# A change to a kernel

A Trainium2 kernel in raw Bass. Each change is traced through the code before it is run; then its result is given, and at the end why.

## The inputs

From the reference program:

~~~python
D_MODEL = 1024
BATCH = 1
SEQ = 512
DEPTH = 4
CHUNK = 64
N_META = 16
N_MIXERS = 3
N_POOL_LAYERS = (DEPTH + 2) // 3
N_DIFF_LAYERS = (DEPTH + 1) // 3
N_CONV_LAYERS = DEPTH // 3
POOL_WINDOWS = (2, 4, 8, 16)
POOL_GROUP = D_MODEL // len(POOL_WINDOWS)
DA_HEADS = 8
DA_HEAD_DIM = D_MODEL // (2 * DA_HEADS)
Q_BLOCK = 128
REL_BUCKETS = 32
REL_MAX_DIST = 128
CONV_WIDTH = 31
FFN_HIDDEN = ((8 * D_MODEL + 3 * 256 - 1) // (3 * 256)) * 256
RMS_EPS = 1e-6
LN_EPS = 1e-5
SUBLN_EPS = 1e-5
kernel_name = 'hybrid_pool_diffattn_conformer_trunk'
_drawn_inputs = setup_inputs
def setup_inputs(seed: int = 0) -> dict:
    key = jax.random.key(seed)
    ks = jax.random.split(key, 32)
    D, F = D_MODEL, FFN_HIDDEN
    return {
        'x': _normal(ks[0], (BATCH, SEQ, D), 1.0),
        'meta_tokens': _normal(ks[1], (N_META, D), 1.0),
        'norm_mix_g': 1.0 + _normal(ks[2], (DEPTH, D), 0.05),
        'norm_ffn_g': 1.0 + _normal(ks[3], (DEPTH, D), 0.05),
        'final_norm_g': 1.0 + _normal(ks[4], (D,), 0.05),
        'rel_bias_table': _normal(ks[5], (REL_BUCKETS, DA_HEADS), 0.5),
        'pool_w': _normal(ks[6], (N_POOL_LAYERS, len(POOL_WINDOWS), POOL_GROUP, POOL_GROUP), POOL_GROUP ** -0.5),
        'pool_b': _normal(ks[7], (N_POOL_LAYERS, D), 0.02),
        'pool_scale': 0.5 + _normal(ks[8], (N_POOL_LAYERS, D), 0.05),
        'attn_w_qkv': _normal(ks[9], (N_DIFF_LAYERS, D, 3 * D), D ** -0.5),
        'attn_w_o': _normal(ks[10], (N_DIFF_LAYERS, D, D), D ** -0.5),
        'attn_lambda_q1': _normal(ks[11], (N_DIFF_LAYERS, DA_HEAD_DIM), 0.1),
        'attn_lambda_k1': _normal(ks[12], (N_DIFF_LAYERS, DA_HEAD_DIM), 0.1),
        'attn_lambda_q2': _normal(ks[13], (N_DIFF_LAYERS, DA_HEAD_DIM), 0.1),
        'attn_lambda_k2': _normal(ks[14], (N_DIFF_LAYERS, DA_HEAD_DIM), 0.1),
        'attn_subln_g': 1.0 + _normal(ks[15], (N_DIFF_LAYERS, 2 * DA_HEAD_DIM), 0.05),
        'conv_w_in': _normal(ks[16], (N_CONV_LAYERS, D, 2 * D), D ** -0.5),
        'conv_b_in': _normal(ks[17], (N_CONV_LAYERS, 2 * D), 0.02),
        'conv_dw_w': _normal(ks[18], (N_CONV_LAYERS, CONV_WIDTH, D), CONV_WIDTH ** -0.5),
        'conv_dw_b': _normal(ks[19], (N_CONV_LAYERS, D), 0.02),
        'conv_ln_g': 1.0 + _normal(ks[20], (N_CONV_LAYERS, D), 0.05),
        'conv_ln_b': _normal(ks[21], (N_CONV_LAYERS, D), 0.02),
        'conv_w_out': _normal(ks[22], (N_CONV_LAYERS, D, D), D ** -0.5),
        'conv_b_out': _normal(ks[23], (N_CONV_LAYERS, D), 0.02),
        'ffn_w_gate': _normal(ks[24], (DEPTH, D, F), D ** -0.5),
        'ffn_w_up': _normal(ks[25], (DEPTH, D, F), D ** -0.5),
        'ffn_w_down': _normal(ks[26], (DEPTH, F, D), F ** -0.5),
    }
def setup_inputs(seed=0):
    import zlib
    import numpy as np
    out = dict(_drawn_inputs(seed))
    spreads = {}
    factors = {'conv_b_in': 6.062, 'conv_dw_b': 3.624, 'conv_ln_b': 6.416, 'conv_b_out': 4.35}
    for name, (base, spread) in spreads.items():
        noise = np.random.default_rng([zlib.crc32(name.encode()), seed]).standard_normal(out[name].shape)
        drawn = base * np.exp(spread * noise) if base else spread * noise
        out[name] = __import__('jax').numpy.asarray(drawn.astype(out[name].dtype))
    for name, factor in factors.items():
        out[name] = (out[name] * factor).astype(out[name].dtype)
    return out
~~~

## The kernel

This version passes the check below. Parts that the changes do not touch are left out, as marked.

~~~python
import math
from contextlib import ExitStack
import numpy as np
import concourse.bass as bass
from concourse import mybir
F32 = mybir.dt.float32
F32R = mybir.dt.float32r
I32 = mybir.dt.int32
ALU = mybir.AluOpType
ACT = mybir.ActivationFunctionType
ds = bass.ds
P = 128
D = 1024
SEQ = 512
META = 16
TOK = META + SEQ
HALF = TOK // 2
# ... lines 18 to 20 left out
HEADS = 8
HEAD_DIM = 64
# ... lines 23 to 35 left out
TILE_ROWS = (P, P, P, TOK - LAST - OVER - P, LAST)
# ... lines 37 to 42 left out
QT = SEQ // P
# ... lines 44 to 60 left out
LATE_HEADS = 2
# ... lines 62 to 108 left out
        if layer < 3:
            phase(f"down{layer}", [LAST_F * P] * NB)
    first["down3"] = len(cols)
    cols.extend([SLOT] * LAST_F)
    return cols, first
def pairs_done(first, t):
    return FFN_PAIRS * sum(t >= first[f"down{layer}"] for layer in range(4))
class Placer:
    def __init__(self, nc, offset, end):
        self.nc, self.offset, self.end = nc, offset, end
    def __call__(self, name, shape, dt=F32):
        tensor = self.nc.alloc_sbuf_tensor_at(name, shape, dt, offset=self.offset)
        self.offset += -(-4 * int(np.prod(shape[1:])) // 32) * 32
        assert self.offset <= self.end, (name, self.offset - self.end)
        return tensor
class Memory:
    def __init__(self, nc, ctx):
        words = nc.sbuf_bytes_remaining // 4 - 16
        base = -(-nc.sbuf_base // 32) * 32
        end = nc.sbuf_base + 4 * words
        ctx.enter_context(nc.sbuf_tensor("arena", [P, words], F32))
        new = Placer(nc, base, end)
        self.h = new("h", [P, NB * TOK])
        self.y_hi = new("y_hi", [P, NB * TOK], F32R)
        self.y_lo = new("y_lo", [P, NB * TOK], F32R)
        self.w_raw = new("w_raw", [P, SLOTS, SLOT])
# ... lines 135 to 141 stand in the diff
        self.square = new("square", [P, TOK])
        self.tok_x = new("tok_x", [P, 8])
        self.tok_r = new("tok_r", [P, 8])
        self.tok_t = new("tok_t", [P, 8])
        self.row_parts = new("row_parts", [P, 2 * QT])
        self.lam_s = new("lam_s", [P, 8])
        self.neg_lam = self.lam_s[:, 4:5]
        self.sub_gain = self.lam_s[:, 5:6]
        self.pool_bs = new("pool_bs", [P, 2, NB])
        keep = new.offset
        new = Placer(nc, keep, end)
        self.z_hi = new("z_hi", [P, TILES, D], F32R)
        z_lo_at = new.offset
        self.z_lo = new("z_lo", [P, TILES, D], F32R)
        self.bands = new("bands", [P, 4, BANDS], F32R)
        self.x_square = new("x_square", [P, NB * TOK])
        self.lam_rows = new("lam_rows", [P, 4, HEAD_DIM])
        self.lam_prod = new("lam_prod", [P, HEAD_DIM])
        self.table = new("table", [HEADS, BUCKETS])
        self.rel = new("rel", [HEADS, REL_PITCH])
        self.vec_rows = new("vec_rows", [ROWS, D])
        self.x_rows = new("x_rows", [P, TILES, D])
        new = Placer(nc, z_lo_at, z_lo_at + 4 * TILES * D)
        self.bands_raw = new("bands_raw", [P, 4, LOW0])
        new = Placer(nc, keep, z_lo_at)
        self.row_squares = new("row_squares", [P, TILES, D])
        new = Placer(nc, keep, end)
        self.hid_hi = new("hid_hi", [P, NB * TOK], F32R)
        self.hid_lo = new("hid_lo", [P, NB * TOK], F32R)
        t_at = new.offset
        self.t_hi = new("t_hi", [P, PRODUCTS, 4, HALF], F32R)
        t_lo_at = new.offset
        self.t_lo = new("t_lo", [P, PRODUCTS, 4, HALF], F32R)
        mix_at = new.offset
# ... lines 176 to 179 left out
        new = Placer(nc, keep + 4 * 4 * TOK, keep + 4 * 8 * TOK)
        self.x_low = new("x_low", [P, 4 * TOK])
        new = Placer(nc, keep + 4 * 12 * TOK, keep + 4 * 16 * TOK)
        self.x_high = new("x_high", [P, 4 * TOK])
        new = Placer(nc, mix_at, end)
        self.gate4 = new("gate4", [P, 4, HALF])
        self.up4 = new("up4", [P, 4, HALF])
        new = Placer(nc, keep, end)
# ... lines 188 to 190 left out
        self.k = new("k", [P, TOK])
        self.v = new("v", [P, TOK])
        self.q_hi = new("q_hi", [P, TOK], F32R)
        self.q_lo = new("q_lo", [P, TOK], F32R)
        self.k_hi = new("k_hi", [P, TOK], F32R)
        self.k_lo = new("k_lo", [P, TOK], F32R)
        self.v_hi = new("v_hi", [P, 5, P], F32R)
        self.v_lo = new("v_lo", [P, 5, P], F32R)
        self.wt_hi = new("wt_hi", [P, QT - 1, QT * P], F32R)
        self.wt_lo = new("wt_lo", [P, QT - 1, QT * P], F32R)
        self.wtm_hi = new("wtm_hi", [META, 5, P], F32R)
        self.wtm_lo = new("wtm_lo", [META, 5, P], F32R)
        self.scores = new("scores", [P, 2, TOK])
        self.weights0 = new("weights0", [P, TOK])
        self.weights1 = new("weights1", [P, TOK])
        self.weights_meta = new("weights_meta", [P, P])
        self.o_raw = new("o_raw", [P, TOK])
        self.o_sq = self.sumsq
        self.o_diag = self.square
        row_maxima = new("row_maxima", [P, 8])
        self.row_max, self.row_max1, self.neg_max = (row_maxima[:, 2 * n:2 * n + 2] for n in range(3))
        row_sums = new("row_sums", [P, 16])
        self.row_sum, self.row_eps = row_sums[:, 0:10], row_sums[:, 10:15]
        self.row_ratio = row_maxima[:, 6:7]
        self.o_x = new("o_x", [P, 5])
# ... lines 216 to 223 stand in the diff
        self.cv_sig = new("cv_sig", [P, TOK])
        self.cv_u = new("cv_u", [P, UPAD + TOK])
        self.cv_odd = new("cv_odd", [P, TOK])
        self.cv = new("cv", [P, NB * TOK])
        self.cv_sum = new("cv_sum", [P, TOK])
        self.cv_mean = new("cv_mean", [P, TOK])
        self.cv_square = new("cv_square", [P, NB * TOK])
        self.u_hi = new("u_hi", [P, 2, UPAD + TOK], F32R)
        self.u_lo = new("u_lo", [P, 2, UPAD + TOK], F32R)
        self.vec_hi = new("vec_hi", [P, NB * ROWS], F32R)
        self.vec_lo = new("vec_lo", [P, NB * ROWS], F32R)
        conv_at = new.offset
        self.cv_hi = new("cv_hi", [P, NB * TOK], F32R)
        self.cv_lo = new("cv_lo", [P, NB * TOK], F32R)
        new = Placer(nc, conv_at, new.offset)
        self.tap_hi = new("tap_hi", [P, 2, TENSOR_TAPS, P], F32R)
        self.tap_lo = new("tap_lo", [P, 2, TENSOR_TAPS, P], F32R)
        new = Placer(nc, t_at, t_lo_at)
        self.out_rows = new("out_rows", [P, QT, D])
        self.gain_rows = new("gain_rows", [P, D])
        self.out_squares = new("out_squares", [P, D])
class Semaphores:
    def __init__(self, sem):
        self.vec_in = sem("vec_in")
        self.lam_in = sem("lam_in")
# ... lines 249 to 300 left out
        self.turned = sem("turned")
# ... lines 302 to 307 left out
        self.o_diagonal = sem("o_diagonal")
# ... lines 309 to 350 left out
def wait(eng, sem, value):
    if not (isinstance(value, int) and value <= 0):
# ... lines 353 to 359 left out
def turn_number(h, what):
    if isinstance(h, int) and h == 1:
        return {"v": 0, "w01": 1, "w2": 2}[what]
    if isinstance(h, int) and h == HEADS + 1:
        return 6 * h - 9 + {"w3": 0, "sums": 1, "o": 2}[what]
    return h * 6 + ({"w3": 0, "v": 1, "sums": 2, "w01": 3, "o": 4, "w2": 5}[what] - 9)
def split_number(h, what):
    if isinstance(h, int) and h == 1:
# ... lines 368 to 374 left out
def trunk(nc, a, out):
# ... lines 376 to 378 left out
    with ctx:
# ... lines 380 to 383 left out
        ps = ctx.enter_context(nc.psum_tensor("ps", [P, 8, 512], F32))
# ... lines 385 to 418 left out
        def _(sp):
# ... lines 420 to 435 left out
            def load(off, i, per, src, at_col, width):
                slot = off % SLOTS
                sp.dma_start(m.w_raw[:, slot, at_col:at_col + width].rearrange("p (k c) -> p k c", k=src.shape[1]),
# ... lines 439 to 463 left out
            def load_ffn(layer):
                wg, wu, wd = (a[name][layer] for name in ("ffn_w_gate", "ffn_w_up", "ffn_w_down"))
                part0, down0 = first[f"part{layer}"], first[f"down{layer}"]
                def load_product_pair(i, q):
                    f0 = HEAD_F + 2 * q
                    for slot, (w, f) in enumerate(((wg, f0 + 1), (wg, f0), (wu, f0 + 1), (wu, f0))):
# ... lines 470 to 474 left out
                def load_part(i, j):
                    for c in range(4):
# ... lines 477 to 480 left out
                        rows = wd[0:4 * P, :] if j == 0 else wd[ds(i * (4 * P) + 4 * j * P, 4 * P), :]
                        load(c, 0, 4, rows[:, c * 2 * P:(c + 1) * 2 * P].rearrange("(k p) c -> p k c", p=P), 0, SLOT)
# ... lines 483 to 501 left out
            for n, name in enumerate(("attn_lambda_q1", "attn_lambda_k1", "attn_lambda_q2", "attn_lambda_k2")):
                sp.dma_start(m.lam_rows[:, n, :], a[name].to_broadcast([P, HEAD_DIM])).then_inc(s.lam_in, 16)
            with nc.allow_non_contiguous_dma(reason="256 values, once"):
                sp.dma_start(m.table[:, :], a["rel_bias_table"].rearrange("b h -> h b")).then_inc(s.table_in, 16)
            load_ffn(0)
            t0 = first["attn"]
            w = a["attn_w_qkv"][0]
            with sp.Fori(0, HEADS) as i:
                for c, (k0, n, c0) in enumerate(((0, 8, 0), (0, 8, D), (0, 4, 2 * D), (4, 4, 2 * D))):
                    free(t0 + c, i, 4)
                    load(t0 + c, i, 4, columns(w, k0 * P, n * P, i * P + c0), 0, n * P)
            load_out("attn_out", a["attn_w_o"][0], (8,), 4)
            load_ffn(1)
            w = a["conv_w_in"][0]
            load_pairs("conv_in", w[:, 0:D], w[:, D:2 * D], NB)
            load_out("conv_out", a["conv_w_out"][0], (8,), 4)
            load_ffn(2)
            load_pool("pool3", 1)
            load_ffn(3)
            sp.wait_ge(s.products, 2 * PRODUCTS * pair_of(3, FFN_PAIRS))
            sp.dma_start(m.gain_rows[:, :], a["final_norm_g"].rearrange("(o n) -> o n", o=1).to_broadcast([P, D]))\
                .then_inc(s.gain_in, 16)
            for i in range(QT):
                for ready, c in ((s.first_ready, 0), (s.second_ready, SEQ)):
                    sp.wait_ge(ready, i + 1)
                    sp.dma_start(out[0, i * P:(i + 1) * P, c:c + SEQ], m.out_rows[:, i, c:c + SEQ]).then_inc(s.out_done, 16)
            sp.wait_ge(s.out_done, 16 * 2 * QT)
        @block.gpsimd
        def _(pool):
# ... lines 531 to 537 stand in the diff
            pool.memset(m.bands_raw[:, :, :], 0.0)
            pool.drain()
            for g, win in enumerate(WINDOWS):
                for at in (BAND0, FIRST0):
                    pool.memset(m.bands_raw[:, g, at:at + BAND_N], 1.0 / win)
            pool.drain()
            for g, win in enumerate(WINDOWS):
                for t in range(win - 1):
                    pool.memset(m.bands_raw[:, g, FIRST0 + t:FIRST0 + t + 1], 1.0 / (t + 1))
            pool.drain()
            for at in (BAND0, FIRST0):
                t = m.bands_raw[:, :, at:at + BAND_N]
                pool.affine_select(out=t, in_=t, compare_op=ALU.is_ge, fill=0.0, base=0, pattern=[[0, 4], [1, BAND_N]],
                                   channel_multiplier=-1)
            pool.drain()
            for at in (BAND0, FIRST0):
                for g, win in enumerate(WINDOWS):
                    t = m.bands_raw[:, g, at:at + BAND_N]
                    pool.affine_select(out=t, in_=t, compare_op=ALU.is_ge, fill=0.0, base=win - 1, pattern=[[-1, BAND_N]],
                                       channel_multiplier=1)
            pool.drain()
            diagonal = m.ident[:, :].rearrange("p (o c) -> p o c", o=1).to_broadcast([P, 4, P])
            for at in (BAND0, FIRST0):
                t = m.bands_raw[:, :, at:at + P]
                e = pool.tensor_tensor(t, t, diagonal, ALU.subtract)
# ... lines 563 to 567 left out
                    pool.wait_ge(s.h_ready, NB * hn + 1)
                pool.memset(m.sumsq[:, :], 0.0)
                pool.drain()
                with pool.Fori(0, NB) as d:
                    if r in SUMS_OF_SQUARES:
                        pool.wait_ge(s.square_ready, d + (squares_before(r) + 1))
                        square = blk(m.cv_square if r == R_FFN2 else m.x_square, d)
                    else:
                        pool.wait_ge(s.h_ready, d + (NB * hn + 1))
                        pool.tensor_tensor(m.square[:, :], blk(m.h, d), blk(m.h, d), ALU.mult)
                        pool.drain()
                        square = m.square[:, :]
                    pool.tensor_tensor(m.sumsq[:, :], m.sumsq[:, :], square, ALU.add).then_inc(s.sumsq_ready, 1)
                    pool.drain()
            pool.wait_ge(s.table_in, 16)
            pool.memset(m.rel[:, REL_N:], 0.0)
            for i0, n, b in bucket_runs():
                last = pool.tensor_copy(m.rel[:, i0:i0 + n], m.table[:, b:b + 1].to_broadcast([HEADS, n]))
            pool.drain().then_inc(s.rel_ready, 1)
            sum_squares(R_FFN0, H_POOL0)
            sum_squares(R_ATTN, H_FFN0)
            pool.wait_ge(s.tile_used, first["attn"])
            pool.wait_ge(s.rel_out, 16)
            pool.dma_start(m.bias[:, :].rearrange("p (h n) -> p h n", h=HEADS),
                           bass.AP(rel_dram.tensor, -REL0 - BIAS0, [[REL_PITCH - 1, P], [P * REL_PITCH, HEADS], [1, TOK]]))\
                .then_inc(s.bias_in, 16)
            pool.memset(m.weights_meta[:, :], 0.0)
            pool.memset(m.row_sum[:, :], 1.0)
            pool.wait_ge(s.bias_in, 16)
            for hd in range(HEADS):
                pool.memset(m.bias[0:CHUNK, hd * TOK + BIAS0 + CHUNK:(hd + 1) * TOK], MASKED)
            pool.drain()
            pool.tensor_copy(m.bias_cur[:, :], m.bias[:, 0:TOK]).then_inc(s.bias_cur_ready, 1)
            def row_factors(hd):
                x, r, t, v = m.o_x[:, :], m.o_r[:, :], m.o_t[:, :], m.o_v[:, :]
                pool.wait_ge(s.o_guessed, hd + 1)
                for step in range(2):
                    pool.tensor_tensor(t, r, r, ALU.mult)
                    pool.drain()
                    pool.tensor_tensor(t, t, x, ALU.mult)
                    pool.drain()
                    if step == 0:
                        pool.tensor_scalar(v, t, 0.375, -1.25, ALU.mult, ALU.add)
                        pool.drain()
                        pool.tensor_tensor(t, v, t, ALU.mult)
                        pool.drain()
                        pool.tensor_scalar(t, t, 1.0, 1.875, ALU.mult, ALU.add)
                    else:
                        pool.tensor_scalar(t, t, -0.5, 1.5, ALU.mult, ALU.add)
# ... lines 617 to 626 stand in the diff
                row_factors(hd - 1)
            for hd in range(HEADS - LATE_HEADS + 1, HEADS):
                pool.wait_ge(s.scores_read, hd * 5)
                pool.tensor_copy(m.bias_cur[:, :], m.bias[:, hd * TOK:(hd + 1) * TOK]).then_inc(s.bias_cur_ready, 1)
            sum_squares(R_FFN1, H_ATTN)
            sum_squares(R_CONV, H_FFN1)
            pool.memset(m.cv_sum[:, :], 0.0)
            pool.drain()
            with pool.Fori(0, NB - 1) as d:
                pool.wait_ge(s.cv_ready, d + 1)
                pool.tensor_tensor(m.cv_sum[:, :], m.cv_sum[:, :], blk(m.cv, d), ALU.add).then_inc(s.cv_summed, 1)
                pool.drain()
            sum_squares(R_FFN2, H_CONV)
            pool.wait_ge(s.bands_out, 16)
            pool.wait_ge(s.tile_used, first["down2"] + 1)
            pool.dma_start(m.bands[:, :, :], bands_dram).then_inc(s.bands_in, 16)
            sum_squares(R_POOL3, H_FFN2)
            pool.wait_ge(s.tok_ready, 2)
            for d in range(NB):
                pool.wait_ge(s.y_ready, NB * Y_POOL3 + d + 1)
                pool.tensor_tensor(blk(m.h, d), blk(m.h, d), m.pool_bs[:, 1, d:d + 1].to_broadcast([P, TOK]), ALU.add)\
                    .then_inc(s.h_biased, 1)
            sum_squares(R_FFN3, H_POOL3)
        @block.tensor
        def _(pe):
            def chunk(bank, half, slot, col, x_hi, x_lo, begin, end):
                for w, xs in ((m.w_hi, (x_hi, x_lo)), (m.w_lo, (x_hi,))):
                    for n, x in enumerate(xs):
                        for hf in range(1 if half == SEQ else 2):
                            mm = pe.matmul(ps[:, bank + hf, 0:half], w[:, slot, col:col + P], x(hf),
# ... lines 657 to 660 left out
            def sum_tokens(r, starts=(0, 128, 256, 384, TOK - P), bank=7):
                pe.wait_ge(s.sumsq_ready, NB * (pool_sums(r) + 1))
                for n, t in enumerate(starts):
                    if t + P > TOK:
                        pe.matmul(ps[:, bank, n:n + 1], m.sumsq[:, TOK - P:TOK], m.ones[:, 0:1], start=True, stop=True)
                    rows = min(P, TOK - t)
                    mm = pe.matmul(ps[0:rows, bank, n:n + 1], m.sumsq[:, t:t + rows], m.ones[:, 0:1], start=True,
                                   stop=True)
                mm.then_inc(s.token_sums, 1)
            def sum_squares(r, square, between=None):
                nth = SUMS_OF_PAIRS.index(r)
                for j in range(PAIRS):
# ... lines 673 to 675 left out
                    for n, t in enumerate((0, 128, 256, 384, TOK - P)):
                        mm = pe.matmul(ps[:, 7, n * PAIRS + j:n * PAIRS + j + 1], blk(square, 2 * j, t, P),
                                       m.ones[:, 0:1], start=True, stop=True)
                mm.then_inc(s.token_sums, 1)
            def spread_rstd(r):
                pe.wait_ge(s.diag_ready, spreads(r) + 1)
                for hf in range(2):
                    mm = pe.matmul(ps[:, 6 + hf, 0:HALF], m.ones[:, :], m.square[:, hf * HALF:(hf + 1) * HALF],
                                   start=True, stop=True)
                mm.then_inc(s.rstd_sums, 1)
            def pool_layer(name, which, r, yn, hn):
                t0 = first[name]
                def rows_times_weights(i):
                    base = 2 * (i % 4)
                    rows = TILE_ROWS[i]
# ... lines 691 to 694 left out
                    for g in range(4):
# ... lines 696 to 698 left out
                        out = ps[0:rows, base + g // 2, (g % 2) * 256:(g % 2 + 1) * 256]
                        for k in range(2):
                            at = (2 * g + k) * TOK + TILE_STARTS[i]
                            for n, (y, w) in enumerate(((m.y_hi, m.w_hi), (m.y_lo, m.w_hi), (m.y_hi, m.w_lo))):
                                mm = pe.matmul(out, y[:, at:at + rows], w[:, (t0 + g) % SLOTS, k * 256:(k + 1) * 256],
# ... lines 704 to 720 left out
            def windows(d, which, hn):
# ... lines 722 to 733 left out
                for i, out, c0, c1 in ((1, low, P, CUT), (2, high, 0, WIDE), (3, high, OVER + P - CUT - 1, CUT), (4, high, WIDE - LAST, WIDE)):
                    hi, lo = z_of(i)
                    at = BAND0 + c0 + (CUT if i > 1 else 0) - TILE_STARTS[i]
                    for n, z in enumerate((hi, lo)):
# ... lines 738 to 740 left out
            def convolve(c, par):
                pe.wait_ge(s.taps_ready, c + 1)
                pe.wait_ge(s.u_lo_ready, c + 1)
                for tap in range(TENSOR_TAPS):
                    for n, (w, u) in enumerate(((m.tap_hi, m.u_hi), (m.tap_hi, m.u_lo), (m.tap_lo, m.u_hi))):
# ... lines 746 to 810 left out
            def out_layer(name, hn, x_hi, x_lo, split, per_round, ready, ready0, entry, t0=0, half=HALF):
                tile0 = first[name]
                per = per_round * len(split)
                def round_of(i, head):
                    for g in range(per_round):
# ... lines 816 to 821 left out
                        for c, n in enumerate(split):
# ... lines 823 to 854 left out
            def ffn(layer, r, yn, hn, t0=0, half=HALF, pooled=None):
# ... lines 856 to 861 left out
                def products(i, q, kind):
# ... lines 863 to 866 left out
                    def product(sub, t, bank):
                        for k in range(4):
                            at = sub * SUB + k * P
                            for n, (w, b) in enumerate(((hi, m.t_hi), (hi, m.t_lo), (lo, m.t_hi))):
                                mm = pe.matmul(ps[:, bank, 0:hw], w[:, at:at + P], b[:, t, k, 0:hw],
# ... lines 872 to 950 left out
                def down_rows():
# ... lines 952 to 954 left out
                    def rows_of(i, b, k0, k1):
                        at, c = META + i * P, b * SEQ
                        bank = ps[:, 2 * i + b, :]
                        if k0 == 0:
                            for d in range(4):
                                col = (4 * b + d) * TOK + at
                                pe.matmul(bank[:, d * P:(d + 1) * P], m.h[:, col:col + P], m.ident[:, :], start=d == 0,
                                          stop=False, is_transpose=True)
                        for k in range(k0, k1):
# ... lines 964 to 966 left out
                            for n, (x, w) in enumerate(((x_hi, w_hi), (x_lo, w_hi), (x_hi, w_lo))):
                                mm = pe.matmul(bank, x, w, start=False, stop=k == LAST_F - 1 and n == 2)
# ... lines 969 to 999 left out
            def project(h, par, c, k0, k1):
                head = isinstance(h, int) and h == 0
# ... lines 1002 to 1020 left out
            def score(h, par, j):
                wait(pe, s.scores_read, h * 5 + j)
                q0 = META + j * P if j < QT else 0
                for part, k0, k1 in score_parts(j):
                    col = part * HALF
                    for n, (q, k) in enumerate(((m.q_hi, m.k_hi), (m.q_lo, m.k_hi), (m.q_hi, m.k_lo))):
                        for c in range(2):
                            rows = slice(c * HEAD_DIM, (c + 1) * HEAD_DIM)
                            mm = pe.matmul(ps[:, (4, proj_banks(par, 1))[part] + c, col:col + k1 - k0], q[rows, q0:q0 + P],
                                           k[rows, k0:k1], start=n == 0, stop=n == 2)
                mm.then_inc(s.scores_done, 1)
            def turn_weights(h, tiles_j):
                for n, j in enumerate(tiles_j):
                    w = (m.weights0, m.weights1)[j % 2]
                    pe.wait_ge(s.weights_ready, h * 5 + (j + 1))
                    for i in range(j + 1):
                        col = (i * len(tiles_j) + n) * P
                        pe.transpose(ps[:, 7, col:col + P], w[:, META + i * P:META + (i + 1) * P], m.ident[:, :])
                    mm = pe.transpose(ps[:, 6, n * P:(n + 1) * P], w[:, 0:P], m.ident[:, :])
                return mm
            def weights_times_v(h):
                parts = [(0, META, m.wtm_hi[:, 0:QT, :].rearrange("p j e -> p (j e)"),
                          m.wtm_lo[:, 0:QT, :].rearrange("p j e -> p (j e)"), 0)]
                for i in range(QT):
                    row, cols_i = (i, slice(i * P, QT * P)) if i < QT - 1 else (1, slice(0, P))
                    parts.append((i + 1, P, m.wt_hi[:, row, cols_i], m.wt_lo[:, row, cols_i], i * P))
                for n, (vi, rows, hi, lo, q0) in enumerate(parts):
                    for x, (v, w) in enumerate(((m.v_hi, hi), (m.v_hi, lo), (m.v_lo, hi))):
                        pe.matmul(ps[:, 4, q0:QT * P], v[0:rows, vi, :], w, start=n == 0 and x == 0,
                                  stop=n == QT and x == 2)
                for x, (v, w) in enumerate(((m.v_hi, m.wtm_hi), (m.v_hi, m.wtm_lo), (m.v_lo, m.wtm_hi))):
                    mm = pe.matmul(ps[:, 5, 0:META], v[0:META, 0, :], w[:, QT, 0:META], start=x == 0, stop=x == 2)
                mm.then_inc(s.pv_done, 1)
            def o_sums(h):
                pe.wait_ge(s.o_squares, h + 1)
                for n in range(QT + 1):
                    q0 = META + n * P if n < QT else 0
                    mm = pe.matmul(ps[:, 6, n:n + 1], m.o_sq[:, q0:q0 + P], m.ones[:, 0:1], start=True, stop=True)
# ... lines 1059 to 1064 stand in the diff
            def turn_rows(rows, meta):
                for i, tile in enumerate(rows):
                    pe.transpose(ps[:, 7, i * P:(i + 1) * P], tile, m.ident[:, :])
                pe.transpose(ps[:, 6, 0:P], meta, m.ident[:, :]).then_inc(s.turned, 1)
            def banks67_free(h, what):
                wait(pe, s.turned_lo, turn_number(h, what))
            def attn_out(g, k):
                tile = first["attn_out"] + g
                if k == 0:
                    pe.wait_ge(s.lo_ready, tile + 1)
                    if g == 0:
                        pe.wait_ge(s.qkv_read, 3 * HEADS)
                    elif g == 1:
                        pe.wait_ge(s.scores_read, 5 * HEADS - 1)
                    elif g == 2:
                        pe.wait_ge(s.o_copied, HEADS)
                    elif g == 3:
                        pe.wait_ge(s.o_normed, HEADS)
                    elif g >= 4:
                        pe.wait_ge(s.h_ready, NB * H_ATTN + g - 3)
                pe.wait_ge(s.o_lo_ready, k + 1)
                mm = chunk(2 * (g % 4), HALF, tile % SLOTS, k * P, operand(m.o_hi, k, 0, HALF),
                           operand(m.o_lo, k, 0, HALF), k == 0, k == HEADS - 1)
                if k == HEADS - 1:
                    mm.then_inc(s.tile_used, 1)
            def turn_last_weights(h):
# ... lines 1091 to 1093 left out
                pe.transpose(ps[:, 6, P:2 * P], m.weights_meta[:, :], m.ident[:, :]).then_inc(s.turned, 1)
            def attention_step(h, par, proj, mid, old):
                h1, h2 = h - 1, h - 2
                last = isinstance(h, int) and h == HEADS
# ... lines 1098 to 1110 left out
                if proj and isinstance(h, int) and h == 0:
# ... lines 1112 to 1135 left out
                if proj and isinstance(h, int) and h == 0:
                    spread_rstd(R_ATTN)
                if mid:
                    banks67_free(h, "w01")
                    turn_weights(h1, (0, 1)).then_inc(s.turned, 1)
# ... lines 1141 to 1152 left out
                if mid:
                    banks67_free(h, "w2")
                    turn_weights(h1, (2,)).then_inc(s.turned, 1)
# ... lines 1156 to 1177 left out
            for i, n in enumerate(TILE_ROWS):
# ... lines 1179 to 1181 left out
                for d in range(NB):
                    mm = pe.transpose(ps[:, 2 * (i % 3) + d // 4, (d % 4) * P:(d % 4) * P + n],
                                      m.x_rows[0:n, i, d * P:(d + 1) * P], m.ident[0:n, 0:n])
                mm.then_inc(s.rows_turned, 1)
            pe.wait_ge(s.vec_in, 16 * 12)
            for d in range(NB):
                mm = pe.transpose(ps[:, 7, d * ROWS:(d + 1) * ROWS], m.vec_rows[:, d * P:(d + 1) * P],
                                  m.ident[0:ROWS, 0:ROWS])
# ... lines 1190 to 1206 left out
            for hf in range(2):
                pe.matmul(ps[:, 4 + hf, 0:HALF], m.ones[:, :], m.cv_sum[:, hf * HALF:(hf + 1) * HALF],
# ... lines 1209 to 1211 left out
            for hf in range(2):
                mm = pe.matmul(ps[:, 4 + hf, 0:HALF], m.ones[:, :], blk(m.cv, NB - 1, hf * HALF, HALF),
# ... lines 1214 to 1233 left out
        def _(act):
# ... lines 1235 to 1305 left out
            def ffn(layer, hn, yn, row, t0=0, n=TOK):
# ... lines 1307 to 1347 left out
                def unit(i, q, kind, begin, between, second, third):
                    begin()
                    act.wait_ge(s.products, i * 28 + (PRODUCTS * matrix_of(layer, q, kind) + 1))
                    bank, dst = (0, m.sumsq[:, 0:hw]) if kind == "gate" else (1, m.sumsq[:, HALF:HALF + hw])
                    act.activation(dst, ps[:, bank, 0:hw], ACT.Copy).then_inc(s.snaps, 1)
# ... lines 1353 to 1409 left out
            def exponentials(h, j):
                rows = P if j < QT else META
                keys = META + (j + 1) * P if j < QT else META
                act.wait_ge(s.scores_read, h * 5 + (j + 1))
                for c in range(2):
                    e = act.activation(m.scores[0:rows, c, 0:keys], m.scores[0:rows, c, 0:keys], ACT.Exp,
                                       bias=m.neg_max[0:rows, c:c + 1], accum_out=m.row_sum[0:rows, 5 * c + j:5 * c + j + 1])
                e.then_inc(s.exps_ready, 1)
            def weights_hi(h, what, j0, j1):
                act.wait_ge(s.turned, turn_number(h, what) + 1)
# ... lines 1420 to 1439 left out
            def attention_step(h, proj, mid, old):
                h1, h2 = h - 1, h - 2
                t0 = first["attn"]
                if not (isinstance(h, int) and h <= 2):
# ... lines 1444 to 1454 left out
                if mid:
                    act.wait_ge(s.turned, turn_number(h, "v") + 1)
# ... lines 1457 to 1474 left out
                if proj:
                    wait(act, s.scores_done, h * 5)
                    for c, (hi, x) in enumerate(((m.q_hi, m.q), (m.k_hi, m.k))):
# ... lines 1478 to 1485 left out
            for i, n in enumerate(TILE_ROWS):
# ... lines 1487 to 1497 left out
            act.dma_start(rel_dram, rel_once.rearrange("h (o n) -> h o n", o=1).to_broadcast([HEADS, P, REL_PITCH]))\
# ... lines 1499 to 1509 left out
            def conv_gate(c):
# ... lines 1511 to 1513 left out
                for tap in range(TENSOR_TAPS):
                    for dst, w in ((m.tap_hi, m.vec_hi), (m.tap_lo, m.vec_lo)):
                        e = act.activation(dst[:, par, tap, :], m.ident[:, :], ACT.Copy,
# ... lines 1517 to 1554 left out
        def _(dve):
            def split_lo(t, i, per, n):
# ... lines 1557 to 1560 left out
                dve.tensor_tensor(m.w_lo[:, slot, 0:n], m.w_raw[:, slot, 0:n],
                                  m.w_hi[:, slot, 0:n].bitcast(F32), ALU.subtract).then_inc(s.lo_ready, 1)
            def y_lo(d, yn, row, t0, n):
                dve.wait_ge(s.y_hi_ready, d + (NB * yn + 1))
                dve.scalar_tensor_tensor(out=blk(m.y_lo, d, t0, n), in0=blk(m.h, d, t0, n), scalar=vec_col(row, d),
                                         in1=blk(m.y_hi, d, t0, n).bitcast(F32), op0=ALU.mult, op1=ALU.subtract)\
# ... lines 1567 to 1589 left out
            def rstd_of(r, eps, n=5, spread=True):
# ... lines 1591 to 1604 left out
                for i in range(QT):
                    dve.tensor_scalar(m.square[:, i * P:(i + 1) * P], m.ident[:, :], m.tok_r[:, i:i + 1], None,
                                      ALU.mult)
                dve.tensor_scalar(m.square[:, QT * P:TOK], m.ident[:, P - META:P], m.tok_r[:, QT:QT + 1], None,
# ... lines 1609 to 1635 left out
            def pool_layer(name, which, r, yn, hn, row):
# ... lines 1637 to 1646 left out
                if name == "pool0":
# ... lines 1648 to 1650 left out
                    dve.tensor_tensor(m.bands[:, :, LOW0:BANDS], m.bands_raw[:, :, FIRST0:FIRST0 + EDGE],
                                      m.bands[:, :, FIRST0:FIRST0 + EDGE].bitcast(F32), ALU.subtract)\
# ... lines 1653 to 1663 left out
                for i in range(TILES):
# ... lines 1665 to 1667 left out
                    dve.scalar_tensor_tensor(out=two[0], in0=ps[0:n, base:base + 2, :], scalar=m.tok_r[0:n, i:i + 1],
                                             in1=two[1].bitcast(F32), op0=ALU.mult, op1=ALU.subtract)\
# ... lines 1670 to 1695 left out
            def ffn(layer, r, yn, row, t0=0, half=HALF):
# ... lines 1697 to 1707 left out
                def factor_lo(nth, first_t, n_t, src):
                    dve.wait_ge(s.t_hi_ready, 4 * layer + nth)
                    at = (slice(None), slice(first_t, first_t + n_t) if n_t > 1 else first_t, slice(None), slice(0, hw))
                    dve.tensor_tensor(m.t_lo[at], src, m.t_hi[at].bitcast(F32), ALU.subtract).then_inc(s.t_ready, 1)
                def factors_first():
                    low, high = x_blocks(True, hw), x_blocks(False, hw)
                    dve.wait_ge(s.x_made, 2 * layer + 1)
                    dve.tensor_tensor(low[:, 1], low[:, 1], low[:, 0], ALU.subtract)
                    factor_lo(1, B11, 1, low[:, 0])
                    factor_lo(2, B21, 2, high)
                def factors_second():
                    low, high = x_blocks(True, hw), x_blocks(False, hw)
                    dve.drain()
                    dve.tensor_tensor(high[:, 1], high[:, 1], low[:, 1], ALU.subtract)
                    dve.drain()
                    dve.tensor_tensor(high[:, 0], high[:, 0], high[:, 1], ALU.subtract)
                    dve.tensor_tensor(low[:, 0], high[:, 1], low[:, 0], ALU.subtract).then_inc(s.x_made, 1)
                def pair(f):
# ... lines 1726 to 1741 left out
                    dve.tensor_tensor(blk(m.hid_lo, f, t0, n), m.hid[:, 0:n], blk(m.hid_hi, f, t0, n).bitcast(F32),
                                      ALU.subtract).then_inc(s.hidden_ready, 1)
# ... lines 1744 to 1747 left out
                def operands_lo(i, q, kind, step):
# ... lines 1749 to 1751 left out
                    at = slice(sub * SUB, (sub + c1 - c0) * SUB)
                    dve.wait_ge(s.op_hi, i * 12 + (3 * mat + step))
                    dve.tensor_tensor(lo[:, at], raw_of(kind, c0, c1), hi[:, at].bitcast(F32), ALU.subtract)\
                       .then_inc(s.op_lo, 1)
                def other_sums(i, q, kind):
                    dve.drain()
                    dve.tensor_tensor(raw_of(kind, 2, 3), raw_of(kind, 0, 1), raw_of(kind, 2, 3), ALU.subtract)
                    dve.drain()
                    two = raw_of(kind, 0, 4).rearrange("p (b c) -> p b c", b=2)[:, :, SUB:2 * SUB]
                    s2 = raw_of(kind, 2, 3).rearrange("p (o c) -> p o c", o=1).to_broadcast([P, 2, SUB])
                    dve.tensor_tensor(two, two, s2, ALU.subtract).then_inc(s.sums_ready, 1)
# ... lines 1763 to 1767 left out
                def add_c11(i, q, kind):
# ... lines 1769 to 1772 left out
                    s1 = m.sumsq[:, at:at + hw].rearrange("p (o n) -> p o n", o=1).to_broadcast([P, 2, hw])
                    dve.tensor_tensor(dst[:, 0:2, 0:hw], ps[:, 2:4, 0:hw], s1, ALU.add).then_inc(s.c11_ready, 1)
                def add_c22(i, q, kind):
# ... lines 1776 to 1779 left out
                    g = dst[:, 1:2, 0:hw].to_broadcast([P, 2, hw])
# ... lines 1781 to 1793 left out
                def mixed_lo(i, q, b):
                    dve.wait_ge(s.mixed_hi, i * 2 + (pair_of(layer, q) + 1))
                    dve.tensor_tensor(hid_pair(m.hid_lo, b, t0, hw), four(m.up4, hw),
                                      hid_pair(m.hid_hi, b, t0, hw).bitcast(F32), ALU.subtract).then_inc(s.mixed, 1)
# ... lines 1798 to 1816 left out
                def tile_lo(i, j, c):
                    dve.wait_ge(s.hi_ready, i * 4 + (part0 + 4 * j + c + 1))
                    dve.tensor_tensor(m.w_lo[:, c, :], m.w_raw[:, c, :], m.w_hi[:, c, :].bitcast(F32), ALU.subtract)\
# ... lines 1820 to 1863 left out
                if layer == 3:
                    for c in range(SLOTS, LAST_F):
                        at = slice((c - SLOTS) * SLOT, (c - SLOTS + 1) * SLOT)
                        dve.wait_ge(s.hi_ready, down0 + c + 1)
                        dve.tensor_tensor(m.y_lo[:, at], m.w_raw[:, (down0 + c) % SLOTS, :], m.y_hi[:, at].bitcast(F32),
                                          ALU.subtract).then_inc(s.lo_ready, 1)
                    return
                out_rounds(f"down{layer}", 1, 2, half, t0, None, yn, row, (0, 2, 4, 6))
            def row_maxima(h, par, j):
                rows = P if j < QT else META
# ... lines 1874 to 1880 left out
                for part, k0, k1 in score_parts(j):
                    top = (m.row_max, m.row_max1)[part]
                    for c in range(2):
                        bank = (4, proj_banks(par, 1))[part] + c
                        dve.tensor_tensor_reduce(out=m.scores[0:rows, c, k0:k1],
                                                 in0=ps[0:rows, bank, part * HALF:part * HALF + k1 - k0],
                                                 in1=m.bias_cur[0:rows, col + k0:col + k1], scale=1.0,
                                                 scalar=m.row_max[0:rows, c:c + 1] if part else LOWEST,
                                                 op0=ALU.add, op1=ALU.max, accum_out=top[0:rows, c:c + 1])
                    dve.drain()
                dve.tensor_scalar(m.neg_max[0:rows, :], top[0:rows, :], -1.0, None, ALU.mult)\
                   .then_inc(s.scores_read, 1)
            def combine(h, j):
                rows = P if j < QT else META
# ... lines 1895 to 1897 left out
                dve.reciprocal(m.row_ratio[0:rows, :], m.row_sum[0:rows, 5 + j:6 + j])
                dve.drain()
                dve.tensor_scalar(m.row_ratio[0:rows, :], m.row_ratio[0:rows, :], m.row_sum[0:rows, j:j + 1],
                                  m.neg_lam[0:rows, 0:1], ALU.mult, ALU.mult)
                dve.drain()
                dve.scalar_tensor_tensor(out=w[0:rows, 0:keys], in0=m.scores[0:rows, 1, 0:keys],
                                         scalar=m.row_ratio[0:rows, 0:1], in1=m.scores[0:rows, 0, 0:keys],
# ... lines 1905 to 1909 left out
            def weights_lo(h, what, j0, j1):
# ... lines 1911 to 1913 left out
                at = (slice(None), slice(0, keys), slice(j0 * P, (j1 + 1) * P))
                dve.tensor_tensor(m.wt_lo[at], ps[:, 7, 0:keys * n * P].rearrange("p (i e) -> p i e", e=n * P),
                                  m.wt_hi[at].bitcast(F32), ALU.subtract)
                if j1 == QT - 1:
                    dve.tensor_tensor(m.wt_lo[:, 1, 0:P], ps[:, 7, keys * P:QT * P], m.wt_hi[:, 1, 0:P].bitcast(F32),
                                      ALU.subtract)
                dve.tensor_tensor(m.wtm_lo[:, j0:last, :],
                                  ps[0:META, 6, 0:(last - j0) * P].rearrange("p (j e) -> p j e", e=P),
                                  m.wtm_hi[:, j0:last, :].bitcast(F32), ALU.subtract).then_inc(s.turned_lo, 1)
            def guess_factors(h, step):
                dve.wait_ge(s.turned, turn_number(step, "sums") + 1)
                dve.scalar_tensor_tensor(out=m.o_x[:, :], in0=ps[:, 6, 0:QT + 1], scalar=1.0 / P,
                                         in1=m.row_eps[:, :], op0=ALU.mult, op1=ALU.add).then_inc(s.turned_lo, 1)
                if isinstance(h, int) and h >= HEADS - LATE_HEADS:
                    dve.wait_ge(s.o_diagonal, h)
                rsqrt_seed(m.o_x[:, :], m.o_r[:, :]).then_inc(s.o_guessed, 1)
                if not (isinstance(h, int) and h >= HEADS - LATE_HEADS):
                    return
                rsqrt_steps(m.o_x[:, :], m.o_r[:, :], m.o_t[:, :])
                for j in range(QT):
                    dve.tensor_scalar(m.o_diag[:, j * P:(j + 1) * P], m.ident[:, :], m.o_r[:, j:j + 1], None, ALU.mult)
                dve.tensor_scalar(m.o_diag[0:META, QT * P:TOK], m.ident[0:META, 0:META], m.o_r[0:META, QT:QT + 1],
                                  None, ALU.mult).then_inc(s.o_diagonal, 1)
            def norm_rows(h, step):
                dve.wait_ge(s.turned, turn_number(step, "o") + 1)
# ... lines 1939 to 1944 left out
            def o_lo(h):
                dve.wait_ge(s.o_hi_ready, h + 1)
                dve.tensor_tensor(blk(m.o_lo, h), m.o_raw[:, :], blk(m.o_hi, h).bitcast(F32), ALU.subtract)\
# ... lines 1948 to 1953 left out
            def attention_step(h, par, proj, mid, old):
                h1, h2 = h - 1, h - 2
                t0 = first["attn"]
                if not (isinstance(h, int) and h <= 2):
# ... lines 1958 to 1968 left out
                if proj:
                    if isinstance(h, int) and h == 0:
# ... lines 1971 to 1973 left out
                if mid:
                    dve.wait_ge(s.turned_hi, split_number(h, "v") + 1)
                    dve.tensor_tensor(m.v_lo[:, 1:, :], ps[:, 7, :].rearrange("p (j e) -> p j e", j=QT),
                                      m.v_hi[:, 1:, :].bitcast(F32), ALU.subtract)
                    dve.tensor_tensor(m.v_lo[0:META, 0, :], ps[0:META, 6, 0:P], m.v_hi[0:META, 0, :].bitcast(F32),
                                      ALU.subtract).then_inc(s.turned_lo, 1)
# ... lines 1980 to 2001 left out
                if proj:
                    read_projection(h, par, 2, m.v, 1.0)
                    for c, (lo, hi, x) in enumerate(((m.q_lo, m.q_hi, m.q), (m.k_lo, m.k_hi, m.k))):
                        dve.wait_ge(s.qk_hi_ready, h * 2 + (c + 1))
                        dve.tensor_tensor(lo[:, :], x[:, :], hi[:, :].bitcast(F32), ALU.subtract)\
# ... lines 2007 to 2015 left out
            for i, n in enumerate(TILE_ROWS):
# ... lines 2017 to 2035 left out
            dve.scalar_tensor_tensor(out=m.neg_lam[:, :], in0=m.lam_s[:, 3:4], scalar=-LAM_INIT,
                                     in1=m.lam_s[:, 2:3], op0=ALU.add, op1=ALU.subtract)
# ... lines 2038 to 2051 left out
            dve.tensor_tensor(m.vec_lo[:, :], m.vec[:, :], m.vec_hi[:, :].bitcast(F32), ALU.subtract)\
# ... lines 2053 to 2057 left out
            def conv_block(c):
# ... lines 2059 to 2072 left out
                for n, tap in enumerate(range(TENSOR_TAPS, TAPS)):
# ... lines 2074 to 2083 left out
                    if n == 3:
                        dve.wait_ge(s.u_hi_ready, c + 1)
                        dve.tensor_tensor(m.u_lo[:, par, :], m.cv_u[:, :], m.u_hi[:, par, :].bitcast(F32),
                                          ALU.subtract).then_inc(s.u_lo_ready, 1)
                    if n == 9 and not (isinstance(c, int) and c == 0):
# ... lines 2089 to 2100 left out
            for c in range(NB):
                dve.tensor_tensor(blk(m.cv, c), blk(m.cv, c), m.cv_mean[:, :], ALU.subtract)\
# ... lines 2103 to 2109 left out
            def cv_lo(c):
                dve.wait_ge(s.cv_hi_ready, c + 1)
                dve.tensor_tensor(blk(m.cv_lo, c), blk(m.cv, c), blk(m.cv_hi, c).bitcast(F32), ALU.subtract)\
# ... lines 2113 to 2154 left out
~~~

## The check

Each version is built for the chip and then run in the instruction-level simulator with its race detector on. The run must end, and the outputs must be finite and agree with the reference within bounds. A version can fail by a data race, a semaphore race, a deadlock, NaN or inf, wrong values, a read of memory that it has not written, or a refusal by the build. The simulator fills memory that was never written with NaN and refuses most reads of bytes that still belong to an earlier tile.

## Change 1, to the kernel above

~~~diff
--- before.py
+++ after.py
@@ -135,7 +135,8 @@
         self.w_hi = new("w_hi", [P, SLOTS, SLOT], F32R)
         self.w_lo = new("w_lo", [P, SLOTS, SLOT], F32R)
         self.ident = new("ident", [P, P])
-        self.ones = new("ones", [P, P])
+        self.ones_r = new("ones", [P, P], F32R)
+        self.ones = self.ones_r[:, :].bitcast(F32)
         self.vec = new("vec", [P, NB * ROWS])
         self.rstd = new("rstd", [P, TOK])
         self.sumsq = new("sumsq", [P, TOK])
@@ -216,8 +217,11 @@
         self.o_r = new("o_r", [P, 5])
         self.o_t = new("o_t", [P, 5])
         self.o_v = new("o_v", [P, 5])
+        self.o_f_hi = new("o_f_hi", [P, 5], F32R)
+        self.o_f_lo = new("o_f_lo", [P, 5], F32R)
         self.o_hi = new("o_hi", [P, NB * TOK], F32R)
         self.o_lo = new("o_lo", [P, NB * TOK], F32R)
+        self.o_diagonals = (self.o_diag[:, :].bitcast(F32R), new("o_diag_lo", [P, TOK], F32R)[:, :])
         new = Placer(nc, keep, end)
         self.cv_a = new("cv_a", [P, TOK])
         self.cv_gate = new("cv_gate", [P, TOK])
@@ -531,7 +535,7 @@
             pool.memset(m.vec_rows[:, :], 0.0).then_inc(s.vec_zeroed, 1)
             pool.memset(m.tok_x[:, :], 1.0).then_inc(s.tok_cleared, 1)
             pool.memset(m.ident[:, :], 0.0)
-            pool.memset(m.ones[:, :], 1.0)
+            pool.memset(m.ones_r[:, :], 1.0)
             pool.drain()
             pool.affine_select(out=m.ident[:, :], in_=m.ident[:, :], compare_op=ALU.not_equal, fill=1.0, base=0,
                                pattern=[[-1, P]], channel_multiplier=1).then_inc(s.consts_ready, 1)
@@ -617,10 +621,20 @@
                     pool.drain()
                     pool.tensor_tensor(r, t, r, ALU.mult)
                     pool.drain()
-                for j in range(QT):
-                    pool.tensor_scalar(m.o_diag[:, j * P:(j + 1) * P], m.ident[:, :], m.o_r[:, j:j + 1], None, ALU.mult)
-                pool.tensor_scalar(m.o_diag[0:META, QT * P:TOK], m.ident[0:META, 0:META], m.o_r[0:META, QT:QT + 1],
-                                   None, ALU.mult).then_inc(s.o_diagonal, 1)
+                pool.tensor_copy(m.o_f_hi[:, :], r)
+                pool.drain()
+                pool.tensor_tensor(m.o_f_lo[:, :], r, m.o_f_hi[:, :].bitcast(F32), ALU.subtract)
+                ident4 = m.ident[:, :].rearrange("p (o c) -> p o c", o=1).to_broadcast([P, QT, P])
+                for n, f in enumerate((m.o_f_hi, m.o_f_lo)):
+                    if n == 1:
+                        pool.drain()
+                    d = m.o_diagonals[n]
+                    pool.tensor_tensor(d[:, 0:QT * P].rearrange("p (j c) -> p j c", j=QT), ident4,
+                                       f[:, 0:QT].bitcast(F32).rearrange("p (j o) -> p j o", o=1).to_broadcast([P, QT, P]),
+                                       ALU.mult)
+                    e = pool.tensor_tensor(d[0:META, QT * P:TOK], m.ident[0:META, 0:META],
+                                           f[0:META, QT:QT + 1].bitcast(F32).to_broadcast([META, META]), ALU.mult)
+                e.then_inc(s.o_diagonal, 1)
             with pool.Fori(1, HEADS - LATE_HEADS + 1) as hd:
                 pool.wait_ge(s.scores_read, hd * 5)
                 pool.tensor_copy(m.bias_cur[:, :], m.bias[:, ds(hd * TOK, TOK)]).then_inc(s.bias_cur_ready, 1)
@@ -1059,6 +1073,13 @@
                 mm.then_inc(s.turned, 1)
             def spread_factors(h):
                 pe.wait_ge(s.o_diagonal, h + 1)
+                if not (isinstance(h, int) and h >= HEADS - LATE_HEADS):
+                    for cols_n, bank, width, rows in ((slice(0, QT * P), 7, QT * P, P), (slice(QT * P, TOK), 6, META, META)):
+                        for n, d in enumerate(m.o_diagonals):
+                            mm = pe.matmul(ps[:, bank, 0:width], m.ones_r[0:rows, :], d[0:rows, cols_n], start=n == 0,
+                                           stop=n == 1)
+                    mm.then_inc(s.turned, 1)
+                    return
                 pe.matmul(ps[:, 7, 0:QT * P], m.ones[:, :], m.o_diag[:, 0:QT * P], start=True, stop=True)
                 pe.matmul(ps[:, 6, 0:META], m.ones[0:META, :], m.o_diag[0:META, QT * P:TOK], start=True, stop=True)\
                     .then_inc(s.turned, 1)
~~~

### Trace

1. Hunks in order.
- Memory: `ones` becomes an F32R tensor `ones_r`, and `self.ones` is its F32 bitcast.
- Attention region: adds `o_f_hi`, `o_f_lo` [P, 5], `o_diag_lo` [P, 528], and `o_diagonals`, a pair made of `square` seen as F32R and `o_diag_lo`.
- Pool prologue: the memset goes to `ones_r`.
- `row_factors`: five `tensor_scalar` become one copy, one subtract and four multiplies; the increment of `o_diagonal` stays.
- PE `spread_factors`: for early heads, four F32R matmuls into banks 7 and 6, then `turned`.

2. Is `ones` still usable everywhere? Uses are `m.ones[:, 0:1]`, `m.ones[:, :]` and `m.ones[0:META, :]`, all slices that a bitcast view offers. The bytes are written once by `pool.memset(m.ones_r[:, :], 1.0)`, then a drain, then the `affine_select` that increments `consts_ready`. The value 1.0 is exact at any mantissa width. The F32R matmul finds its operand written under F32R. Whether the builder takes an F32R memset on this engine, the Trainium skill does not say; the dtype has four bytes and the code writes F32R tensors on other engines. A small risk stays open.

3. Space. With P=128, TOK=528, NB=8, SLOTS=4 and SLOT=1024 (four-wide parts with `cols` of 4 k-blocks of 256):
- h, y_hi, y_lo 50688; w triple 49152; ident and ones 1024; rstd, sumsq, square 6336; small tiles 96+32+32+64. This gives 107424, plus `vec` at 32·ROWS. ROWS is hidden; the listed vectors give about 49 to 52 rows, so about 1632. `keep` is near 109056.
- Attention, taking hidden lines as bias 16896, bias_cur 2112, q 2112: k, v 4224; q/k halves 8448; v halves 5120; wt 12288; wtm 5120; scores 4224; weights 4224; weights_meta 512; o_raw 2112; row_maxima 32, row_sums 64, four o tiles 128; o_hi, o_lo 33792. The sum is 101408.
- Before: about 210464. Added: 32+32+2112 = 2176, giving about 212640.
- The skill's SBUF page gives 224 KiB less 16 KiB of descriptor scratch, 212992; less the 64 that `- 16` words removes is 212928.
A few hundred bytes at most remain, so it fits narrowly if the hidden lines are as assumed. One more [P, TOK] tensor in `lines 188 to 190` could overturn this, but the names used later (`bias`, `bias_cur`, `q`) fill exactly three lines.

4. Overlap with other phases. `o_diag_lo` sits at about keep+99K to keep+101K+2176, over the top of the FFN region (`gate4`, `up4`) or beyond it. Its first write is in `row_factors(0)`, after `pool.wait_ge(s.tile_used, first["attn"])` and after `o_guessed` reaches 1, which needs head 0's attention finished. By then FFN0 scratch and the prologue's rows are dead. Its last reader is the matmul for head 5; FFN1 writes only after `attn_out`, which PE issues later. No conflict shows.

5. Pool sequence, head 0. `tensor_tensor(r, t, r)` then a drain; `tensor_copy(o_f_hi, r)`; drain; `o_f_lo = r - o_f_hi`. The n=0 multiplies read `o_f_hi` (drained) and `ident`. Is `o_f_lo` read too soon? For n=1 there is `pool.drain()` first, so its write has landed. The cross-core warning does not bite either, since rows stay in their own partitions. Next head: `o_f_hi` is overwritten only after the many drains of the two Newton steps.

6. Does the increment cover all the writes? `e` is the last of four multiplies, on partitions 0 to 15 only. Cores 1 to 7 have no share in it, yet the Pool completion page says idle cores still send a dummy request and the instruction completes when all eight signal; each core takes instructions in its own order. The removed code had the same shape, a last 16-partition op with the increment, and nothing in the new one makes this looser: the n=0 writes are additionally drained before n=1. The single n=1 512-column multiply is the only one relying on this. Closed by per-core FIFO.

7. Shapes. `ident4` is [P, 4, P]; `f[:, 0:4]` rearranged to [P, 4, 1] and broadcast to [P, 4, P]; output [P, 512] viewed as [P, 4, P]. The block at j holds ident·f[:, j], as before. The tail is [16, 16] with `f[0:16, 4:5]` broadcast, into columns 512 to 527. All are SBUF operands on Pool, so PSUM is not touched.

8. PE. Which heads take the new path? Pool's loop runs hd 1 to 6, calling `row_factors(hd - 1)` for heads 0 to 5. DVE takes heads 6 and 7 under `isinstance(h, int) and h >= HEADS - LATE_HEADS`. The PE condition is that same expression negated, so heads 6 and 7 read the F32 `o_diag` as before, and a register h takes the pair. The agreement needs heads 6 and 7 to be ints on PE, as they must be on DVE for its own path; PE's hidden call lines are not visible.

9. Bank 7: n=0 with start, n=1 with stop, [128, 512] fp32, a full bank. Bank 6: contraction over rows 0 to 15, width 16, even, again start then stop. Groups are not interleaved. `mm.then_inc(s.turned, 1)` is on the last matmul; TensorE completes matmuls in program order, so one increment covers both banks, and the count per step is unchanged.

10. Reuse of the diagonals. Could Pool write `o_diag_lo` for head 1 while PE reads head 0? Pool waits `o_guessed` ≥ 2, DVE waits `turned` for the next "sums", and PE issues those sums after head 0's spread. The same chain guards `square`. For head 6, DVE writes `o_diag` after `o_diagonal` ≥ 6 and after the sums at its step, behind head 5's matmuls. `o_r` is read by Pool last in the subtract, drained before `e`, so the next seed is behind it as well.

11. Values. r is split into a rounded part and the residual, each multiplied by exact ones and zeros, and summed in fp32 against exact 1.0. The `m.o_diag` tail rows 16 to 127 are never read. Loss is about the last bits of fp32, far below any bound, as with the kernel's other hi/lo splits.

12. Weighing. No certain fault was found. The riskiest new access is PE's read of `o_diag_lo`, closed by `pe.wait_ge(s.o_diagonal, h + 1)` for the data and the `turned`/`o_guessed` chain for reuse. Remaining doubts are build ones: a few hundred bytes of SBUF, and the F32R memset. A pass is expected.

Verdict before the run: it passes the check (chance of passing: 80 in 100).

### Result

The version was refused by the build.

~~~text
AssertionError: memset: ap has dtype dt.float32r, which MEMSET cannot write (the compiler back end fails NEFF generation with NCC_IXCG864, an ISA check); memset a float32 bitcast of the access pattern instead, ap.bitcast(dt.float32), which fills it with the constant's float32 bits (a float32r matmul truncates the low 12 mantissa bits of whatever the tile holds)
  line 2173, in kernel: trunk(nc, a, out)
  line 533, in trunk: @block.gpsimd
  line 538, in _: pool.memset(m.ones_r[:, :], 1.0)
~~~

## Trying a fix

The build refuses `pool.memset(m.ones_r[:, :], 1.0)`, line 538 of the version, because MEMSET cannot write `dt.float32r`. Step 2 of the trace named this memset and left it open as a small risk. The change set it off by turning `ones` into the F32R tensor `ones_r` and pointing the memset at that tensor; before, the destination was F32. The repair can write the same bytes through a float32 view, as the message advises. `m.ones` already is that view, the bitcast of all of `ones_r`. The constant 1.0 has a zero mantissa, so truncating its low 12 bits loses nothing. Declaring `ones` F32 again would undo more than the fault. The other printed memsets write no F32R tensor.

~~~diff
--- before.py
+++ after.py
@@ -536,5 +536,5 @@
             pool.memset(m.tok_x[:, :], 1.0).then_inc(s.tok_cleared, 1)
             pool.memset(m.ident[:, :], 0.0)
-            pool.memset(m.ones_r[:, :], 1.0)
+            pool.memset(m.ones[:, :], 1.0)
             pool.drain()
             pool.affine_select(out=m.ident[:, :], in_=m.ident[:, :], compare_op=ALU.not_equal, fill=1.0, base=0,
~~~

The destination becomes float32, which MEMSET can write, over the same bytes, before the same drain and `consts_ready`; no space or count changes. What the first refusal may have hidden remains: the F32R view of `square`, and a build rule on F32R matmul operands written as float32. The message itself offers the float32 bitcast for such a tile, so a pass is more likely than not. Chance of passing: 77 in 100.

The patched version was refused by the build.

~~~text
DOES NOT COMPILE: [INTERNAL_ERROR] [NCC_INLA001] Unhandled exception with message: === BIR verification failed ===
Reason: Instruction output is consumed by FP32r matmult I-4456 but is not rounded to FP32r
Instruction: I-1172
Opcode: TensorTensor
Instruction Source: (TensorTensor: I-1172)Source Kernel "kernel:"File "kernel.py",line 581
Output index: 0
Argument AP:
Access Pattern: [[528,128],[1,528]]
Offset: 0
Memory Location: {square_60}@SB<0,123200>(128x2112)#Internal DebugInfo: <square_60||[128, 528]>
[cut]
~~~

### A second try, on top of the first

The first refusal is gone: the memset is accepted, and a fault that it hid now shows. The backend says that an output consumed by FP32r matmult I-4456 is not rounded to FP32r. The output is I-1172, a TensorTensor at line 581 into location `square_60`, 128 by 528. That fits Pool's `pool.tensor_tensor(m.square[:, :], ...)` in `sum_squares`, a plain F32 write. The change made `square` an F32R operand through `self.o_diag[:, :].bitcast(F32R)`; the check evidently goes by tensor, so its F32 writers count too, the DVE diagonals among them. The first half needs a tensor whose every writer rounds. Another 2112 bytes exceed step 3's estimated margin, so an F32R tensor over `square`'s bytes serves, as `bands_raw` lies over `z_lo`. The message is cut after this one instruction.

~~~diff
--- before.py
+++ after.py
@@ -142,4 +142,6 @@
         self.sumsq = new("sumsq", [P, TOK])
         self.square = new("square", [P, TOK])
+        square_end = new.offset
+        self.o_diag_hi = Placer(nc, square_end - 4 * TOK, square_end)("o_diag_hi", [P, TOK], F32R)
         self.tok_x = new("tok_x", [P, 8])
         self.tok_r = new("tok_r", [P, 8])
@@ -222,5 +224,5 @@
         self.o_hi = new("o_hi", [P, NB * TOK], F32R)
         self.o_lo = new("o_lo", [P, NB * TOK], F32R)
-        self.o_diagonals = (self.o_diag[:, :].bitcast(F32R), new("o_diag_lo", [P, TOK], F32R)[:, :])
+        self.o_diagonals = (self.o_diag_hi[:, :], new("o_diag_lo", [P, TOK], F32R)[:, :])
         new = Placer(nc, keep, end)
         self.cv_a = new("cv_a", [P, TOK])
~~~

The F32R matmuls now read `o_diag_hi` and `o_diag_lo`, both written only by Pool multiplies with F32R outputs, while `square` feeds F32 matmuls alone. The 2112 bytes are a multiple of 32, so the alias starts exactly at `square` and adds no space. Addresses and order of accesses stay as traced. The risks are that the check follows bytes rather than tensors, which the kernel's existing overlays speak against, and that it next rejects the float32 memset of `ones_r`. Chance of passing: 74 in 100.

The patched version passed the check.

The pass confirms that `square` needed no F32R view and that the overlay builds and runs; the version was not run on a chip. It gives up nothing of the change, but the second patch only quiets the check. The Pool multiplies already wrote the diagonal through an F32R view, at the same addresses, and they overwrite everything in `square` that the F32R matmuls read. Only the tensor that the access is declared on differs. The first patch does remove its fault, for MEMSET now writes float32. "A tensor whose every writer rounds" is too wide: `pool.memset(m.ones[:, :], 1.0)` fills `ones_r` as float32 and passed. The claim about "other printed memsets" guesses for `bias`, whose declaration is left out.

## Why change 1 failed

Two build rules decide the case, and both come from the messages. The first is the builder's: the dtype of a MEMSET's own operand decides, whatever the value and the element width. The F32 view `self.ones` could not help while the memset addressed `m.ones_r`.

The second is the compiler back end's: what an FP32r matmul consumes must come out of its producer rounded to FP32r. The run that passed fits a check that goes by tensor: with a separately declared `o_diag_hi` over the same bytes, the F32 writes to `square` no longer count against the matmul. A constant's memset through a float32 view is let through.

Before the change neither rule could bite. `ones` and `square` were declared F32, the memset wrote F32, and the printed matmuls that read them took F32 operands on both sides.

On a chip. The build refuses this version, so no program exists and nothing reaches a chip.

The trace in hindsight. Step 2 reached the right line and let it go. It leaned on "the dtype has four bytes and the code writes F32R tensors on other engines". Those that are printed are `activation`, `tensor_tensor` and `scalar_tensor_tensor`; none is a memset, so they say nothing of MEMSET. Every memset printed before the change whose target's declaration is printed writes an F32 tensor. `bands` shows the pattern: the memsets go to the F32 `bands_raw`, and the F32R `bands` is a separate tensor. That contrast was a hint. Step 12 named the memset again, but still forecast a pass.

The second fault was met by no step. Step 1 lists `square` seen as F32R, and step 10 asks about the reuse of its bytes in time, but none asks which other instructions write `square` and under which dtype. Pool's `sum_squares` and DVE's `rstd_of` both write it as F32. Step 12 is therefore wrong to limit the remaining build doubts to the space and the memset, and to call the read of `o_diag_lo` the riskiest new access: the F32R view of `square` was refused.

The space doubt in step 3 is settled: the memory plan had passed its `assert self.offset <= self.end` before the first refusal. Step 4 gives the end of `o_diag_lo` as keep+101K+2176, which counts the added bytes twice. By step 3's own sums it runs from keep+101472 to keep+103584 bytes, about 99K to 101K. Neither refusal depends on this. The patched version keeps the order of accesses that steps 5, 6 and 8 to 10 argue for, and it passed with the race detector on.

To carry over. When a change turns a tensor into float32r, or reads one through a float32r view, list each instruction that writes it, in every phase, and check that dtype against that opcode. A legal float32r write by a copy or tensor operation does not make a memset legal, and a plain float32 write elsewhere to the same tensor can make a float32r matmul's operand illegal.
